# A change to a kernel

A Trainium2 kernel in Tile. Each change is traced through the code before it is run; then its result is given, and at the end why.

## The inputs

From the reference program:

~~~python
D_MODEL = 1024
BATCH = 1
SEQ = 512
DEPTH = 1
HEAD_DIM = 64
BLOCK = 128
EPS = 1e-6
NEG_INF = -1e30
SWA_Q_HEADS = 8
SWA_KV_HEADS = 2
SWA_WINDOW = 128
DIL_PATTERNS = ((128, 1), (512, 4), (2048, 16))
N_DIL = 3
DIL_HEADS = 4
SSM_GROUP = 16
SSM_GROUPS = 32
SSM_WIDTH = SSM_GROUP * SSM_GROUPS
SSM_STATE = 64
DT_MIN = 1e-3
DT_MAX = 1e-1
N_BRANCH = 3
FFN_DIM = 2816
CONV_WIDTH = 3
A_Q = SWA_Q_HEADS * HEAD_DIM
A_KV = SWA_KV_HEADS * HEAD_DIM
B_Q = N_DIL * DIL_HEADS * HEAD_DIM
B_KV = DIL_HEADS * HEAD_DIM
GATE_W = N_BRANCH * D_MODEL
IN_SPLITS = (A_Q, A_KV, A_KV, B_Q, B_KV, B_KV, SSM_WIDTH, GATE_W)
IN_WIDTH = A_Q + 2 * A_KV + B_Q + 2 * B_KV + SSM_WIDTH + GATE_W
kernel_name = "hybrid_swa_dilated_s5_gated_block"
~~~

The reference program's inputs, by name, type and shape:

~~~text
x: float32 [1, 512, 1024]
norm_mix: float32 [1, 1024]
w_in: float32 [1, 1024, 5632]
attn_sinks: float32 [1, 8]
ssm_lambda_re: float32 [1, 32, 64]
ssm_lambda_im: float32 [1, 32, 64]
ssm_log_dt: float32 [1, 32]
ssm_b_re: float32 [1, 32, 64, 16]
ssm_b_im: float32 [1, 32, 64, 16]
ssm_c_re: float32 [1, 32, 16, 64]
ssm_c_im: float32 [1, 32, 16, 64]
ssm_d: float32 [1, 512]
w_glu: float32 [1, 512, 512]
b_glu: float32 [1, 512]
w_branch_a: float32 [1, 512, 1024]
w_branch_b: float32 [1, 256, 1024]
w_branch_c: float32 [1, 512, 1024]
w_out: float32 [1, 1024, 1024]
norm_ffn: float32 [1, 1024]
w_up: float32 [1, 1024, 5632]
conv_w: float32 [1, 3, 5632]
conv_b: float32 [1, 5632]
w_down: float32 [1, 2816, 1024]
norm_final: float32 [1024]
~~~

## The kernel

This version passes the check below. Parts that the changes do not touch are left out, as marked.

~~~python
import math
from contextlib import ExitStack
import concourse.bass as bass
import concourse.tile as tile
from concourse import mybir
from concourse._compat import with_exitstack
from concourse.masks import make_identity
F32 = mybir.dt.float32
F32R = mybir.dt.float32r
I32 = mybir.dt.int32
AF = mybir.ActivationFunctionType
ALU = mybir.AluOpType
AX = mybir.AxisListType
T = 512
DM = 1024
KD = DM // 128
NT = T // 128
FF = 2816
NF = FF // 128
EPS = 1e-6
NEG = -1e30
SCALE = 0.125
C_QA, C_KA, C_VA, C_QD, C_KD, C_VD, C_U, C_G = 0, 512, 640, 768, 1536, 1792, 2048, 2560
# ... lines 24 to 30 left out
):
    nc = tc.nc
    V, S, G, PE, SY = nc.vector, nc.scalar, nc.gpsimd, nc.tensor, nc.sync
    ctx.enter_context(tc.manual_schedule())
    const = ctx.enter_context(tc.tile_pool(name="const", bufs=1))
    st = ctx.enter_context(tc.tile_pool(name="st", bufs=4))
    hp_ = ctx.enter_context(tc.tile_pool(name="hT", bufs=1))
    yp = ctx.enter_context(tc.tile_pool(name="y8k", bufs=3))
    sl = ctx.enter_context(tc.tile_pool(name="sl", bufs=46))
    dr = ctx.enter_context(tc.tile_pool(name="dr", bufs=2, space=bass.MemoryType.DRAM))
    psp = ctx.enter_context(tc.tile_pool(name="psp", bufs=2, space=bass.MemoryType.PSUM))
    PSB = {"mm": 2, "sc": 2, "pt": 2, "o": 2}
    def slot(shape, dt=F32, name="s"):
        return sl.tile(shape, dt, tag="s", name=name)
    def y8(shape, dt=F32, name="y"):
        return yp.tile(shape, dt, tag="y8", name=name)
    def bank(tag, shape=(128, 512), name=None):
        return psp.tile(list(shape), F32, tag=tag, bufs=PSB[tag], name=name or tag)
    def cst(shape, name, dt=F32):
        return const.tile(shape, dt, name=name)
    def copy_act(o, i, scale=None):
        if scale is None:
            S.activation(o, i, AF.Copy)
        else:
            S.activation(o, i, AF.Copy, scale=scale)
    class Chunk:
        def __init__(self, loads, pieces):
            self.loads, self.defs, self.p = loads, pieces, {}
            self.own = pieces[0][2] is not None
        def load(self):
            self.raw = st.tile([128, 2048], F32, tag="raw", bufs=2, name="raw")
            for dst, src in self.loads:
                SY.dma_start(dst(self.raw), src)
        def split(self, i, hi_eng=None, lo_eng=None):
            shape, pairs, mk = self.defs[i]
            hi, lo = (mk or piece)(shape, "whi"), (mk or piece)(shape, "wlo")
            for view, src in pairs:
                r = src(self.raw)
                if hi_eng is None:
                    copy_act(view(hi), r)
                else:
                    hi_eng.tensor_copy(view(hi), r)
                (lo_eng or V).tensor_tensor(view(lo), r, view(hi).bitcast(F32), op=ALU.subtract)
            self.p[i] = (hi, lo)
    def piece(shape, tag):
        return st.tile(shape, F32R, tag=tag, name=tag)
    def full(t):
        return t
    def cols(w, c0):
        def v(r):
            return r[:, :].rearrange("p (k n) -> p k n", n=256)
        c = Chunk([(v, w.rearrange("(k p) n -> p k n", p=128)[:, :, c0:c0 + 256])],
                  [([128, 4, 256], [(lambda t: t[:, :, :], lambda r, i=i: v(r)[:, 4 * i:4 * i + 4, :])], None)
                   for i in range(2)])
        c.get = lambda k, a: tuple(t[:, k % 4, a * 128:a * 128 + 128] for t in c.p[k // 4])
        return c
    def qcols(w, cc):
        def v(r):
            return r[:, :].rearrange("p (k g n) -> p k g n", g=2, n=128)
        def src(r, i, j):
            return v(r)[:, 4 * i:4 * i + 4].rearrange("p k g (j d) -> p k j g d", j=2)[:, :, j, :, :]
# ... lines 92 to 103 left out
        def v(r):
            return r[:, :].rearrange("p (k n) -> p k n", n=n)
# ... lines 106 to 108 left out
        def get(k, a):
            o = a * 128 % pc
            return tuple(t[:, k, o:o + 128] for t in c.p[a * 128 // pc])
# ... lines 112 to 114 left out
        def v(r):
            return r[:, 0:nk * 512].rearrange("p (k n) -> p k n", n=512)
# ... lines 117 to 124 left out
    def mm3(ps, w, xh, xl, first, last):
        wh, wl = w
        PE.matmul(ps, wh, xh, start=first, stop=False)
        PE.matmul(ps, wh, xl, start=False, stop=False)
        PE.matmul(ps, wl, xh, start=False, stop=last)
    def mm3m(ps, xh, xl, w, first, last):
        wh, wl = w
        PE.matmul(ps, xh, wh, start=first, stop=False)
        PE.matmul(ps, xh, wl, start=False, stop=False)
        PE.matmul(ps, xl, wh, start=False, stop=last)
    def tile_mm(ps, w, c, nk, act, o=slice(0, T)):
        for k in range(nk):
            xh, xl = act(k)
            mm3(ps[:, o], w.get(k, c), xh[:, o], xl[:, o], k == 0, k == nk - 1)
    units = []
    plan = {}
    def add(chunk, fn):
        units.append((chunk, fn))
        return len(units) - 1
    def before(u, *fns):
        plan.setdefault(u, []).extend(fns)
    def run(first, live):
        order, last, count = [], {}, {}
        for u, (c, _) in enumerate(units):
            if id(c) not in last:
                order.append(c)
            last[id(c)] = u
            count[id(c)] = count.get(id(c), 0) + 1
        state = {"loaded": 1, "live": live}
        done = [0] * len(order)
        done[0] = len(first.defs)
        def load_to(n):
            while state["loaded"] < min(n, len(order)):
                order[state["loaded"]].load()
                state["loaded"] += 1
        def split_to(ci, n):
            if ci >= len(order):
                return
            c = order[ci]
            while done[ci] < min(n, len(c.defs)):
                if not c.own:
                    if state["live"] == 4:
# ... lines 167 to 169 left out
                done[ci] += 1
            if done[ci] == len(c.defs):
                load_to(ci + 3)
        load_to(3)
        cur, used = -1, {}
        for u, (c, fn) in enumerate(units):
            ci = order.index(c)
            cur = max(cur, ci)
            split_to(ci, 99)
            assert done[ci] == len(c.defs)
            k = used[ci] = used.get(ci, 0) + 1
            if cur + 1 < len(order):
                split_to(cur + 1, -(-len(order[cur + 1].defs) * k // count[id(c)]))
            for f in plan.get(u, []):
                f()
            fn()
            if last[id(c)] == u and not c.own:
                state["live"] -= 4 if c is first else len(c.defs)
    mhalf = cst([128, 1], "mhalf")
    V.memset(mhalf, -0.5)
    warm = cst([128, 1], "warm")
    S.activation(warm, mhalf, AF.Tanh)
    ident = cst([128, 128], "ident")
    make_identity(nc, ident)
    xa = [y8([128, 2, DM], name=f"x{i}") for i in range(2)]
    def load_x(t):
        SY.dma_start(xa[t // 2][:, t % 2, :], x[0, t * 128:(t + 1) * 128, :])
    load_x(0)
    load_x(1)
    vrow = cst([20, 128], "vrow")
    SY.dma_start(vrow[0:8, :], norm_mix.rearrange("o (k p) -> (o k) p", p=128))
    SY.dma_start(vrow[8:16, :], norm_ffn.rearrange("o (k p) -> (o k) p", p=128))
    SY.dma_start(vrow[16:20, :], b_glu.rearrange("o (k p) -> (o k) p", p=128))
    cu = [cols(w_in[0], C_U + c * 256) for c in range(2)]
    cu[0].load()
    load_x(2)
    load_x(3)
    prow = cst([80, 128], "prow")
    V.memset(prow, 0.0)
    lrow = cst([80, 34], "lrow")
    SY.dma_start(prow[0:16, :], lam_re.rearrange("o (q g) p -> (o q) (g p)", g=2))
    SY.dma_start(prow[16:32, :], lam_im.rearrange("o (q g) p -> (o q) (g p)", g=2))
    SY.dma_start(lrow[32:48, 32:34], log_dt.rearrange("o (q g) -> (o q) g", g=2))
    SY.dma_start(lrow[64:80, 0:32], d_skip.rearrange("o (q c) -> (o q) c", c=32))
    cu[1].load()
    braw = [slot([128, 16, 16], name="braw") for _ in range(2)]
    for tl, src in zip(braw, (b_re, b_im)):
        SY.dma_start(tl, src.rearrange("o (q g) p h -> (o g p) q h", g=2))
    craw = [slot([128, 4, 2, 64], name="craw") for _ in range(2)]
    for tl, src in zip(craw, (c_re, c_im)):
        for d in range(2):
            SY.dma_start(tl[:, :, d, :], src.rearrange("o (a b) h p -> (o b h) a p", b=8))
    sink = cst([128, 8], "sink")
    SY.dma_start(sink, attn_sinks.to_broadcast([128, 8]))
    hT = [hp_.tile([128, KD, T], F32R, tag=n, name=n) for n in ("hTh", "hTl")]
    stat = cst([128, 32], "stat")
    def rstd_of(dst, ss):
        V.tensor_scalar(dst, ss, 1.0 / DM, EPS, op0=ALU.mult, op1=ALU.add)
        G.tensor_tensor(dst, dst, mhalf.to_broadcast(list(dst.shape)), op=ALU.pow)
    def to_hT(pair, xs, gcol, dst, tags, hook=lambda kk: None):
        for kk in range(KD // 2):
            pb = bank(tags[kk % len(tags)], (128, 2, 256), name="nt")
            for a in range(2):
                for t in range(2):
                    k = 2 * kk + a
                    PE.transpose(pb[:, a, t * 128:(t + 1) * 128], xs[t](k), ident)
            for a in range(2):
                k = 2 * kk + a
                o = slice(pair * 256, pair * 256 + 256)
                S.activation(dst[0][:, k, o], pb[:, a, :], AF.Copy, scale=gcol[:, k:k + 1])
                V.scalar_tensor_tensor(dst[1][:, k, o], pb[:, a, :], gcol[:, k:k + 1],
                                       dst[0][:, k, o].bitcast(F32), op0=ALU.mult, op1=ALU.subtract)
            hook(kk)
    vcol = cst([128, 20], "vcol")
    bglu_h = cst([128, 4], "bglu_h")
    def square1(t):
        junk = st.tile([128, DM], F32, tag="whi", name="junk")
        S.activation(junk, xa[t // 2][:, t % 2, :], AF.Square, accum_out=stat[:, t:t + 1])
    def scale1(t):
        xv = xa[t // 2][:, t % 2, :]
        rstd_of(stat[:, 4 + t:5 + t], stat[:, t:t + 1])
        V.tensor_scalar(xv, xv, stat[:, 4 + t:5 + t], None, op0=ALU.mult)
    def trans1(pair):
        to_hT(pair, [lambda k, i=i: xa[pair][:, i, k * 128:(k + 1) * 128] for i in range(2)], vcol[:, 0:8], hT,
              ("pt", "sc", "pt", "sc"))
    def h_act(k):
        return hT[0][:, k, :], hT[1][:, k, :]
    P0_, P1_ = slice(0, 256), slice(256, 512)
    uT = [None]
    ups = {}
    def u_first(c):
        for a in range(2):
            ups[c, a] = bank("mm" if c == 0 else "o")
            for wl in range(2):
                for k in range(KD):
                    w, (xh, xl) = cu[c].get(k, a), h_act(k)
                    if wl:
                        PE.matmul(ups[c, a][:, P0_], w[1], xh[:, P0_], start=False, stop=k == KD - 1)
                    else:
                        PE.matmul(ups[c, a][:, P0_], w[0], xh[:, P0_], start=k == 0, stop=False)
                        PE.matmul(ups[c, a][:, P0_], w[0], xl[:, P0_], start=False, stop=False)
    def u_second(c):
        if c == 0:
            uT[0] = y8([128, 4, T], name="uT")
        for a in range(2):
            tile_mm(ups[c, a], cu[c], a, KD, h_act, P1_)
            copy_act(uT[0][:, 2 * c + a, :], ups[c, a])
    maskA = cst([128, 256], "maskA")
    maskB = cst([128, 256], "maskB")
    mask2 = cst([128, 128], "mask2")
    nsink = cst([128, 8], "nsink")
    i32 = cst([128, 32], "i32")
    mod4 = cst([128, 4], "mod4")
    def masks_pool():
        G.memset(maskA, 0.0)
        G.memset(maskB, 0.0)
        for m_, strict in ((maskA, 1), (maskB, 0)):
            G.affine_select(out=m_[:, 128:256], in_=m_[:, 128:256], pattern=[[-1, 128]], base=0,
                            channel_multiplier=1, compare_op=ALU.is_ge, fill=NEG)
            G.affine_select(out=m_[:, 0:128], in_=m_[:, 0:128], pattern=[[1, 128]], base=-strict,
                            channel_multiplier=-1, compare_op=ALU.is_ge, fill=NEG)
    def masks_dve():
        V.tensor_reduce(mod4, ident[:, :].rearrange("p (a b) -> p b a", b=4), axis=AX.X, op=ALU.add)
        V.tensor_scalar(mod4, mod4, -1.0, -NEG, op0=ALU.add, op1=ALU.mult)
        V.tensor_tensor(mask2[:, :].rearrange("p (a b) -> p a b", b=4),
                        maskB[:, 128:256].rearrange("p (a b) -> p a b", b=4),
                        mod4[:, None, :].to_broadcast([128, 32, 4]), op=ALU.min)
        V.tensor_scalar(nsink, sink, -1.0, None, op0=ALU.mult)
        V.tensor_reduce(i32, ident[:, :].rearrange("p (b c) -> p c b", c=32), axis=AX.X, op=ALU.add)
    cnt = [0]
    def tiny(n=16, dt=F32):
        cnt[0] += 1
        return cst([128, n], f"t{cnt[0]}", dt)[:, :]
    def ts(o, i, s1, op0, s2=None, op1=None):
        if op1 is None:
            V.tensor_scalar(o, i, s1, None, op0=op0)
        else:
            V.tensor_scalar(o, i, s1, s2, op0=op0, op1=op1)
        return o
    def stt(o, a, s, b, op0, op1):
        V.scalar_tensor_tensor(o, a, s, b, op0=op0, op1=op1)
        return o
    def tt(o, a, b, op, eng=None):
        (eng or V).tensor_tensor(o, a, b, op=op)
        return o
    MUL, ADD, SUB = ALU.mult, ALU.add, ALU.subtract
    MAGIC = 12582912.0
    def exact_exp(o, i):
        c = ts(tiny(), i, -87.0, ALU.max, 88.0, ALU.min)
        k = ts(tiny(), c, 1.0 / math.log(2.0), MUL, MAGIC, ADD)
        ts(k, k, MAGIC, SUB)
        r = stt(tiny(), k, -0.693359375, c, MUL, ADD)
        stt(r, k, 2.12194440e-4, r, MUL, ADD)
        p = ts(tiny(), r, 1.0 / 5040.0, MUL)
        for f in (720.0, 120.0, 24.0, 6.0, 2.0, 1.0):
            stt(p, p, 1.0 / f, r, ADD, MUL)
        e = tiny(dt=I32)
        ts(e, k, 127.0, ADD, 8388608.0, MUL)
        return stt(o, p, 1.0, e.bitcast(F32), ADD, MUL)
    def exact_sincos(sn, cs, th):
        k = ts(tiny(), th, 2.0 / math.pi, MUL, MAGIC, ADD)
        ts(k, k, MAGIC, SUB)
        r = stt(tiny(), k, -1.5703125, th, MUL, ADD)
        stt(r, k, -4.837512969970703125e-4, r, MUL, ADD)
        stt(r, k, -7.549789948768648e-8, r, MUL, ADD)
        r2 = tt(tiny(), r, r, MUL)
        s = ts(tiny(), r2, -1.9515295891e-4, MUL)
        stt(s, s, 8.3321608736e-3, r2, ADD, MUL)
        stt(s, s, -1.6666654611e-1, r2, ADD, MUL)
        stt(s, s, 1.0, r, ADD, MUL)
        c = ts(tiny(), r2, 2.443315711809948e-5, MUL)
        stt(c, c, -1.388731625493765e-3, r2, ADD, MUL)
        stt(c, c, 4.166664568298827e-2, r2, ADD, MUL)
        stt(c, c, -0.5, r2, ADD, MUL)
        ts(c, c, 1.0, ADD)
        f = ts(tiny(), k, 0.25, MUL, -0.375, ADD)
        ts(f, f, MAGIC, ADD)
        ts(f, f, MAGIC, SUB)
        q = stt(tiny(), f, -4.0, k, MUL, ADD)
        e1, e2, e3 = (ts(tiny(), q, float(v), ALU.is_equal) for v in (1, 2, 3))
        odd = tt(tiny(), e1, e3, ADD)
        even = ts(tiny(), odd, -1.0, MUL, 1.0, ADD)
        sg = tt(tiny(), e2, e3, ADD)
        ts(sg, sg, -2.0, MUL, 1.0, ADD)
        cg = tt(tiny(), e1, e2, ADD)
        ts(cg, cg, -2.0, MUL, 1.0, ADD)
        a, b = tt(tiny(), s, even, MUL), tt(tiny(), c, odd, MUL)
        tt(a, a, b, ADD)
        tt(sn, a, sg, MUL)
        a, b = tt(tiny(), c, even, MUL), tt(tiny(), s, odd, MUL)
        tt(a, a, b, ADD)
        tt(cs, a, cg, MUL)
    def cmul(o, a, b, t, eng=None):
        tt(t[0], a[0], b[0], MUL, eng)
        tt(t[1], a[1], b[1], MUL, eng)
        tt(t[2], a[0], b[1], MUL, eng)
        tt(t[3], a[1], b[0], MUL, eng)
        tt(o[0], t[0], t[1], SUB, eng)
        tt(o[1], t[2], t[3], ADD, eng)
    pcol = cst([128, 80], "pcol")
    lr, li, ld, dcol = pcol[:, 0:16], pcol[:, 16:32], pcol[:, 32:48], pcol[:, 64:80]
    dt_, mag, sn, cs, ar, ai, fr, fi, mag4 = (tiny() for _ in range(9))
    W, Vw, V0, V0b, DI, eb, ea = [], [], [], [], [], [], []
    def bc(v):
        return v[:, :, None].to_broadcast([128, 16, 16])
    def ssm_exp():
        V.tensor_copy(prow[32:48, :].rearrange("q (g p) -> q g p", g=2),
                      lrow[32:48, 32:34, None].to_broadcast([16, 2, 64]))
        V.tensor_copy(prow[64:80, :].rearrange("q (b c) -> q b c", b=4),
                      lrow[64:80, None, 0:32].to_broadcast([16, 4, 32]))
        pp = bank("pt")
        PE.transpose(pp[:, 0:80], prow, ident[0:80, 0:80])
        V.tensor_copy(pcol, pp[:, 0:80])
        exact_exp(dt_, ld)
        exact_exp(mag, tt(tiny(), lr, dt_, MUL))
    def ssm_trig():
        exact_sincos(sn, cs, tt(tiny(), li, dt_, MUL))
        tt(ar, mag, cs, MUL)
        tt(ai, mag, sn, MUL)
        ct = [tiny() for _ in range(4)]
        def csq(a):
            o = (tiny(), tiny())
            cmul(o, a, a, ct, G)
            return o
        pw = [csq(csq((cs, sn)))]
        for _ in range(6):
            pw.append(csq(pw[-1]))
        te, ta = slot([128, 2, 16, 16], name="eb"), slot([128, 2, 16, 8], name="ea")
        tc_ = slot([128, 4, 16, 8], name="esc")
        eb.extend(te[:, i] for i in range(2))
        ea.extend(ta[:, i] for i in range(2))
        for tab, lv, p0 in ((eb, 4, 0), (ea, 3, 4)):
            G.memset(tab[0][:, :, 0:1], 1.0)
            G.memset(tab[1][:, :, 0:1], 0.0)
            for l in range(lv):
                n = 1 << l
                p = [v[:, :, None].to_broadcast([128, 16, n]) for v in pw[p0 + l]]
                cmul([tab[i][:, :, n:2 * n] for i in range(2)], [tab[i][:, :, 0:n] for i in range(2)], p,
                     [tc_[:, i, :, 0:n] for i in range(4)], G)
    wt = []
    def ssm_b():
        nr = ts(tiny(), ar, -1.0, ADD)
        den = tt(tiny(), lr, lr, MUL)
        tmp = tt(tiny(), li, li, MUL)
        tt(den, den, tmp, ADD)
        V.reciprocal(den, den)
        tt(fr, nr, lr, MUL)
        tt(fi, ai, lr, MUL)
        tt(tmp, ai, li, MUL)
        tt(fr, fr, tmp, ADD)
        tt(fr, fr, den, MUL)
        tmp2 = tt(tiny(), nr, li, MUL)
        tt(fi, fi, tmp2, SUB)
        tt(fi, fi, den, MUL)
        tt(mag4, mag, mag, MUL)
        tt(mag4, mag4, mag4, MUL)
        W.append(y8([128, 2, 4, 16, 16], name="W"))
        wt.extend(slot([128, 2, 16, 16], name="wt") for _ in range(2))
        cmul([W[0][:, i, 3] for i in range(2)], [b[:, :, :] for b in braw], [bc(fr), bc(fi)],
             [t[:, i] for t in wt for i in range(2)])
    def ssm_bpow(tau):
        cmul([W[0][:, i, tau] for i in range(2)], [W[0][:, i, tau + 1] for i in range(2)], [bc(ar), bc(ai)],
             [t[:, i] for t in wt for i in range(2)])
    def ssm_c():
        v0 = slot([128, 2, 16, 16], name="V0")
        for i in range(2):
            pb = bank("pt")
            for a in range(4):
                PE.transpose(pb[:, a * 128:(a + 1) * 128], craw[i][:, a].rearrange("r d p -> r (d p)"), ident)
            pbv = pb[:, :].rearrange("p (q g h) -> p q g h", g=2, h=16)
            for g in range(2):
                copy_act(v0[64 * g:64 * g + 64, i], pbv[64 * g:64 * g + 64, :, g, :])
        V0.extend(v0[:, i] for i in range(2))
        DI.append(slot([128, 16, 32], name="DI"))
        tt(DI[0], i32[:, None, :].to_broadcast([128, 16, 32]), dcol[:, :, None].to_broadcast([128, 16, 32]), MUL)
        for i in range(2):
            V0b.append(slot([128, 16, 2, 16], name="V0b"))
            G.memset(V0b[i], 0.0)
            for g in range(2):
                p = slice(64 * g, 64 * g + 64)
                copy_act(V0b[i][p, :, g, :], V0[i][p], scale=None if i == 0 else -1.0)
    def ssm_cpow():
        Vw.append(y8([128, 2, 4, 16, 16], name="Vw"))
        vt = [slot([128, 2, 16, 16], name="vt") for _ in range(2)]
        prev = V0
        for k in range(4):
            nxt = [Vw[0][:, i, k] for i in range(2)]
            cmul(nxt, prev, [bc(ar), bc(ai)], [t[:, i] for t in vt for i in range(2)], G)
            prev = nxt
    BD, INJ, OB, TZ, US = {}, {}, {}, {}, {}
    def expand(dst, src, j, scale=None):
        G.memset(dst, 0.0)
        for g in range(2):
            p = slice(64 * g, 64 * g + 64)
            copy_act(dst[p, :, :, g, :], src[p].rearrange("p k (t j) h -> p t k j h", j=4)[:, :, :, j, :], scale=scale)
    def ssm_bd(j):
        BD[j] = [slot([128, 4, 4, 2, 16], name="bd") for _ in range(2)]
        for i in range(2):
            expand(BD[j][i], W[0][:, i], j)
        US[j] = slot([128, 4, 128], name="us")
        for tau in range(4):
            V.tensor_copy(US[j][32 * tau:32 * tau + 32],
                          uT[0][32 * j:32 * j + 32].rearrange("p t (c a) -> p t c a", a=4)[:, :, :, tau])
    def ssm_inj(j):
        bd = BD.pop(j)
        INJ[j] = [slot([128, 4, 128], name="inj") for _ in range(2)]
        for i in range(2):
            pb = bank("pt")
            for t in range(4):
                PE.transpose(pb[:, t * 128:(t + 1) * 128],
                             bd[i][:, t].rearrange("p k g h -> p (k g h)"), ident)
            copy_act(INJ[j][i][:, :, :], pb[:, :].rearrange("p (t c) -> p t c", t=4))
        pk = bank("o", (128, 4, 32))
        for t in range(4):
            for i in range(2):
                PE.matmul(pk[:, t, :], bd[i][:, t].rearrange("p k g h -> p (k g h)"),
                          V0b[i][:, 4 * t + j].rearrange("p g h -> p (g h)"), start=(i == 0), stop=(i == 1))
        tz = TZ[j] = slot([128, 4, 4, 32], name="tz")
        G.memset(tz, 0.0)
        for ti in range(4):
            for to in range(ti, 4):
                b = 3 - (to - ti)
                o = tz[32 * ti:32 * ti + 32, :, to, :]
                if to == ti:
                    tt(o, pk[96:128, :, :], DI[0][96:128].rearrange("p (t j) c -> p t j c", j=4)[:, :, j, :], ADD)
                else:
                    copy_act(o, pk[32 * b:32 * b + 32, :, :])
    def ssm_ob(j):
        OB[j] = [slot([128, 4, 4, 2, 16], name="ob") for _ in range(2)]
        for i in range(2):
            expand(OB[j][i], Vw[0][:, i], j, None if i == 0 else -1.0)
    yS = []
    Es, Xs, A4s = {}, {}, {}
    def ssm_e(j):
        def v(tab):
            return tab.rearrange("p (t j) b -> p t j b", j=4)[:, :, j, :]
        b = [v(t)[:, :, None, :].to_broadcast([128, 4, 8, 16]) for t in eb]
        a = [v(t)[:, :, :, None].to_broadcast([128, 4, 8, 16]) for t in ea]
        E = [slot([128, 4, 8, 16], name="E") for _ in range(2)]
        t0 = slot([128, 4, 8, 16], name="et")
        tt(E[0], b[0], a[0], MUL, G)
        tt(t0, b[1], a[1], MUL, G)
        tt(E[0], E[0], t0, SUB, G)
        tt(E[1], b[0], a[1], MUL, G)
        tt(t0, b[1], a[0], MUL, G)
        tt(E[1], E[1], t0, ADD, G)
        Es[j] = [e[:, :, :, :].rearrange("p t a b -> p (t a b)") for e in E]
        A4s[j] = slot([128, 4, 128], name="a4")
        V.tensor_copy(A4s[j], mag4.rearrange("p (t j) -> p t j", j=4)[:, :, j:j + 1].to_broadcast([128, 4, 128]))
        V.memset(A4s[j][:, :, 0:1], 0.0)
    def ssm_m1(j):
# ... lines 521 to 536 left out
        V.tensor_tensor_scan(a, a4, zr, 0.0, op0=MUL, op1=ADD)
        V.tensor_tensor_scan(b, a4, zi, 0.0, op0=MUL, op1=ADD)
        X = [slot([128, 4, 128], name="X") for _ in range(2)]
        x3 = slot([128, 512], name="xt")[:, :]
        def sh(v):
            return v.rearrange("p (t c) -> p t c", c=128)[:, :, 0:127]
# ... lines 543 to 551 left out
    def ssm_m2(j):
# ... lines 553 to 555 left out
        py = bank("o", (128, 4, 128))
# ... lines 557 to 561 left out
        for tau in range(4):
# ... lines 563 to 565 left out
            else:
                copy_act(o, py[32 * tau:32 * tau + 32])
    def to_nat(src, name, strided=False):
        pb = bank("pt")
        v = src[:, :].rearrange("p (i r) -> p r i", r=4) if strided else src[:, :].rearrange("p (b i) -> p b i", b=4)
# ... lines 571 to 576 left out
    def proj_unit(chunk, a, key):
        def fn():
            ps = bank("mm")
            tile_mm(ps, chunk, a, KD, h_act)
            proj[key] = slot([128, T], name="pj")
            copy_act(proj[key], ps)
        return add(chunk, fn)
    ya = []
    VA = []
    def attn_a(i):
        nk = 1 if i == 0 else 2
        k0 = 0 if i == 0 else (i - 1) * 128
        mx, nm, l, es = (cst([128, 8], f"{n}{i}") for n in ("mxA", "nmA", "lA", "esA"))
        kA = proj["kA"]
        P = {}
        for jp in range(2):
            pb = [bank("sc", (128, 2, 256)) for _ in range(2)]
            for a in range(2):
                for g in range(2):
                    p = slice(64 * g, 64 * g + 64)
                    PE.matmul(pb[g][:, a, 0:nk * 128], proj["qA", 2 * jp + a][p, i * 128:i * 128 + 128],
                              kA[p, k0:k0 + nk * 128], start=True, stop=True)
            for g in range(2):
                sm = slot([128, 2, 256], name="smA")
                for a in range(2):
                    h = g * 4 + 2 * jp + a
                    P[h] = sm[:, a, 0:nk * 128]
                    V.tensor_tensor_reduce(out=P[h], in0=pb[g][:, a, 0:nk * 128],
                                           in1=maskA[:, 256 - nk * 128:256], scale=1.0, scalar=-3e38,
                                           op0=ADD, op1=ALU.max, accum_out=mx[:, h:h + 1])
            if jp == 0:
                yield
        stt(nm, mx, -SCALE, nsink, MUL, ALU.min)
        tt(es, sink, nm, ADD)
        S.activation(es, es, AF.Exp)
        for h in range(8):
            S.activation(P[h], P[h], AF.Exp, bias=nm[:, h:h + 1], scale=SCALE, accum_out=l[:, h:h + 1])
        tt(l, l, es, ADD)
        V.reciprocal(l, l)
        for h in range(8):
            ts(P[h], P[h], l[:, h:h + 1], MUL)
        yield
        if not ya:
            ya.extend(y8([128, 4, T], F32R, name=f"ya{n}") for n in range(2))
        po = bank("o")
        for kb in range(nk):
            pTs = []
            for g in range(2):
                pb = bank("pt")
                for j in range(4):
                    PE.transpose(pb[:, j * 128:(j + 1) * 128], P[g * 4 + j][:, kb * 128:(kb + 1) * 128], ident)
                pT = slot([128, T], name="pTA")
                copy_act(pT, pb)
                pTs.append(pT)
            yield
            for g in range(2):
                PE.matmul(po[64 * g:64 * g + 64, :], VA[0][:, k0 // 128 + kb, 64 * g:64 * g + 64], pTs[g],
                          start=(kb == 0), stop=(kb == nk - 1), skip_group_check=True)
        pov = po[:, :].rearrange("p (j q) -> p j q", j=4)
        o = slice(i * 128, i * 128 + 128)
        copy_act(ya[0][:, :, o], pov)
        tt(ya[1][:, :, o], pov, ya[0][:, :, o].bitcast(F32), SUB)
        yield
    zh, zl, yc = {}, {}, []
    GC = math.sqrt(2.0 / math.pi)
# ... lines 642 to 651 left out
    def glu_unit(chunk, t):
        def fn():
            if not yc:
                yc.extend(y8([128, 4, T], F32R, name=f"yc{i}") for i in range(2))
            ps = bank("mm")
            tile_mm(ps, chunk, t, 4, lambda k: (zh[k], zl[k]))
            a = slot([128, T], name="gl")
            S.activation(a, ps, AF.Tanh, bias=bglu_h[:, t:t + 1], scale=0.25)
            stt(a, a, 1.0, yS[0][:, t, :], ADD, MUL)
            copy_act(yc[0][:, t, :], a, scale=0.25)
            stt(yc[1][:, t, :], a, 0.25, yc[0][:, t, :].bitcast(F32), MUL, SUB)
        return add(chunk, fn)
    yb = {}
    VB = {}
    def r4(v):
        return v.rearrange("p (i r) -> p r i", r=4)
    def attn_b(hp):
# ... lines 669 to 700 left out
        d1 = dr.tile([T, 4], F32, tag="d1", name="d1")
        nlp = cst([128, 4, 2, 2], f"nlpB{hp}")
        SQ = G
# ... lines 704 to 745 left out
        d2 = dr.tile([T, 2], F32, tag="d2", name="d2")
# ... lines 747 to 796 left out
    m, th = {}, {}
    def gate_unit(chunk, a, b, d):
        def fn():
            ps = bank("mm")
            tile_mm(ps, chunk, a, KD, h_act)
            t = slot([128, T], name="th")
            S.activation(t, ps, AF.Tanh, scale=0.5)
            if b == 0:
                m[d] = t
            else:
                th[b, d] = t
        return add(chunk, fn)
    def gate_chunks(b):
        return [cols(w_in[0], C_G + b * DM + c * 256) for c in range(4)]
    mh, ml = {}, {}
    def branch_unit(chunk, a, nk, act, b, d):
        def fn():
            ps = bank("mm")
            tile_mm(ps, chunk, a, nk, act)
            if b == 0:
                stt(m[d], m[d], 1.0, ps, ADD, MUL)
                return
            t = th.pop((b, d))
            stt(t, t, 1.0, ps, ADD, MUL)
            tt(m[d], m[d], t, ADD, G if b == 1 else V)
            if b == 2:
                mh[d], ml[d] = slot([128, T], F32R, name="mh"), slot([128, T], F32R, name="ml")
                copy_act(mh[d], m[d], scale=0.5)
                stt(ml[d], m[d], 0.5, mh[d][:, :].bitcast(F32), MUL, SUB)
        return add(chunk, fn)
    def branch_units(nk, loads, act, b):
        n = 2048 // nk
        us_ = []
        for c in range(DM // n):
            ch = rows(nk, n, loads(c * n, n))
            for a in range(n // 128):
                us_.append(branch_unit(ch, a, nk, act, b, c * (n // 128) + a))
        return us_
    x1 = []
    acc = {}
    ssq, fss = cst([128, 16], "ssq"), cst([128, 16], "fss")
    xs = {}
    h2 = []
    def h2_act(k):
        return h2[0][:, k, :], h2[1][:, k, :]
    def residual(t, half, ps, sq):
        o = slice(half * 512, half * 512 + 512)
        v = x1[t // 2][:, t % 2, o]
        tt(v, v, ps, ADD)
        S.activation(ps, v, AF.Square, accum_out=sq[:, half * 4 + t:half * 4 + t + 1])
    def rms(t, sq):
# ... lines 848 to 850 left out
        return r
    def out_unit(chunk, pair, half, ci, last):
        def fn():
            if not x1:
                x1.extend(y8([128, 2, DM], name=f"x1{i}") for i in range(2))
                for t in range(NT):
                    SY.dma_start(x1[t // 2][:, t % 2, :], x[0, t * 128:(t + 1) * 128, :])
            toks = (2 * pair, 2 * pair + 1)
            first = ci == (0 if half == 0 else 0)
            order = [(t, k) for k in range(4) for t in toks]
            if first:
                for t in toks:
                    acc[t] = bank(("sc", "o") [half] if pair == 0 else ("sc", "mm")[half], name="acc")
            if ci == 1:
                order = [(t, k) for t in toks for k in range(4)]
            for t, k in order:
                kk = ci * 4 + k
                o = slice(t * 128, t * 128 + 128)
                mm3m(acc[t], mh[kk][:, o], ml[kk][:, o], chunk.get(k), kk == 0, kk == KD - 1)
                if kk == KD - 1:
                    residual(t, half, acc[t], ssq)
                    if last:
                        r = rms(t, ssq)
                        xs[t] = [slot([128, 512], name="xs") for _ in range(2)]
                        for hf in range(2):
                            ts(xs[t][hf], x1[t // 2][:, t % 2, hf * 512:hf * 512 + 512], r, MUL)
        return fn
    def norm2(pair):
        if not h2:
            h2.extend(hp_.tile([128, KD, T], F32R, tag=n, name=n + "2") for n in ("hTh", "hTl"))
        to_hT(pair, [lambda k, x_=xs[2 * pair + i]: x_[k // 4][:, k % 4 * 128:k % 4 * 128 + 128] for i in range(2)],
              vcol[:, 8:16], h2, ("pt", "pt"))
    cpar = cst([128, 4, NF * 2], "cpar")
    cws = []
    def conv_load():
        for i in range(2):
            cws.append(slot([88, 128], name="cw"))
            for a in range(2):
                k = 2 * i + a
                src = conv_w[0, k] if k < 3 else conv_b[0]
                SY.dma_start(cws[i][44 * a:44 * a + 44, :], src.rearrange("(k p) -> k p", p=128))
    def conv_params():
        for i in range(2):
            pb = bank("pt")
            PE.transpose(pb[:, 0:88], cws[i], ident[0:88, 0:88])
            V.tensor_copy(cpar[:, 2 * i:2 * i + 2, :].rearrange("p a k -> p (a k)"), pb[:, 0:88])
    def conv(dst, ps, f):
        S.activation(dst, ps, AF.Identity, bias=cpar[:, 3, f:f + 1], scale=cpar[:, 2, f:f + 1])
        stt(dst[:, 1:T], ps[:, 0:T - 1], cpar[:, 1, f:f + 1], dst[:, 1:T], MUL, ADD)
        stt(dst[:, 2:T], ps[:, 0:T - 2], cpar[:, 0, f:f + 1], dst[:, 2:T], MUL, ADD)
    gh, gl, cc = {}, {}, {}
    fps = {}
    def up_use(c, a, val):
        ps = fps.pop((c, a, val))
        if c not in cc:
            cc[c] = y8([128, 4, T], name="cc")
# ... lines 907 to 916 left out
        copy_act(gh[f], v)
        tt(gl[f], v, gh[f][:, :].bitcast(F32), SUB)
    def up_unit(chunk, c, a, val, o, tag):
        def fn():
            if o.start == 0:
                fps[c, a, val] = bank(tag, name="up")
            tile_mm(fps[c, a, val], chunk, a, KD, h2_act, o)
            if o.stop == T:
                up_use(c, a, val)
        return fn
    gfin = []
    def load_gfin():
        gfin.append(hp_.tile([128, DM], F32, tag="hTh", name="gfin"))
        SY.dma_start(gfin[0], norm_final[None, :].to_broadcast([128, DM]))
    DTAG = (("mm", "mm", "o", "o"), ("sc", "sc", "pt", "pt"))
    def down_unit(chunk, half, k0, n):
        def fn():
            if k0 == 0:
                for t in range(NT):
                    acc[t] = bank(DTAG[half][t], name="acc")
            order = [(t, k) for k in range(n) for t in range(NT)]
            if k0 + n == NF:
                order = [(t, k) for t in range(NT) for k in range(n)]
            for t, k in order:
                o = slice(t * 128, t * 128 + 128)
                kk = k0 + k
                mm3m(acc[t], gh[kk][:, o], gl[kk][:, o], chunk.get(k), kk == 0, kk == NF - 1)
                if kk == NF - 1:
                    residual(t, half, acc[t], fss)
                    if half == 1:
                        r = rms(t, fss)
                        row = x1[t // 2][:, t % 2, :]
                        for hf in range(2):
                            o = slice(hf * 512, hf * 512 + 512)
                            stt(row[:, o], row[:, o], r, gfin[0][:, o], MUL, MUL)
                            SY.dma_start(out[0, t * 128:(t + 1) * 128, o], row[:, o])
        return fn
    masks_pool()
    wup = bank("o", name="wup")
    for i in range(44):
        PE.transpose(wup[:, 0:128], ident, ident)
    square1(0)
    scale1(0)
    square1(1)
    scale1(1)
    pv = bank("o")
    PE.transpose(pv[:, 0:20], vrow, ident[0:20, 0:20])
    V.tensor_copy(vcol, pv[:, 0:20])
    V.tensor_scalar(bglu_h, vcol[:, 16:20], 0.5, None, op0=ALU.mult)
    cu[0].split(0, None, G)
    trans1(0)
    cu[0].split(1, V, V)
    square1(2)
    square1(3)
    u_first(0)
    scale1(2)
    scale1(3)
    cu[1].split(0, V, G)
    cu[1].split(1, V, G)
    trans1(1)
    masks_dve()
    u_first(1)
    u_second(0)
    add(cu[1], lambda: u_second(1))
    for c in range(2):
        ch = qcols(w_in[0], c)
        for a in range(2):
            proj_unit(ch, a, ("qA", 2 * c + a))
    ch = cols(w_in[0], C_KA)
# ... lines 986 to 995 left out
    def loads_a(c0, n):
        v = w_branch_a[0].rearrange("(g j d) n -> g d j n", g=2, j=4)
        return [(lambda r, g=g: r[64 * g:64 * g + 64, :, :], v[g][:, :, c0:c0 + n]) for g in range(2)]
# ... lines 999 to 1015 left out
    branch_units(4, lambda c0, n: [(lambda r: r, wc[:, :, c0:c0 + n])],
                 lambda k: (yc[0][:, k, :], yc[1][:, k, :]), 2)
    u_out = len(units)
    mk = lambda shape, tag: slot(shape, F32R, name="wo")
    ko = [krows(w_out[0], 4 * (i % 2), 4, 512 * (i // 2), mk if i < 2 else None) for i in range(4)]
    for pair, half, last in ((0, 0, False), (0, 1, True), (1, 1, False), (1, 0, True)):
        for ci in range(2):
            add(ko[2 * half + ci], out_unit(ko[2 * half + ci], pair, half, ci, last))
    u_up = len(units)
    for c in range(NF // 2):
        cg, cv = cols(w_up[0], c * 256), cols(w_up[0], FF + c * 256)
        for o in ((P0_, P1_) if c == 0 else (slice(0, T),)):
            for val, ch in enumerate((cg, cv)):
                for a in range(2):
                    add(ch, up_unit(ch, c, a, val, o, ("mm", "o")[val]))
    u_down = len(units)
    for half in range(2):
        k0 = 0
        for n in (2, 4, 4, 4, 4, 4):
            ch = krows(w_down[0], k0, n, half * 512)
            add(ch, down_unit(ch, half, k0, n))
            k0 += n
    def st_(g):
        return lambda: next(g)
    A = [attn_a(i) for i in range(4)]
    B = [attn_b(i) for i in range(2)]
    before(0, ssm_exp)
    before(0, ssm_trig)
    before(0, ssm_b, ssm_c)
    before(1, lambda: ssm_bpow(2), ssm_cpow)
    before(2, lambda: ssm_bpow(1), lambda: ssm_bpow(0))
    before(3, lambda: ssm_bd(0))
    before(4, lambda: ssm_inj(0), lambda: ssm_bd(1), lambda: ssm_e(0))
    before(5, lambda: ssm_inj(1), lambda: ssm_bd(2), lambda: ssm_ob(0))
    before(6, lambda: ssm_inj(2), lambda: ssm_bd(3), lambda: ssm_m1(0), lambda: ssm_e(1))
    before(7, lambda: ssm_inj(3), st_(A[0]), lambda: ssm_ob(1))
    before(8, lambda: VA.append(to_nat(proj["vA"], "VA")), st_(A[0]), lambda: ssm_ob(2), lambda: ssm_ob(3))
    before(9, lambda: ssm_m2(0), lambda: ssm_m1(1), lambda: ssm_e(2))
    before(10, st_(A[0]), st_(A[1]))
    before(11, st_(A[0]), st_(A[1]))
# ... lines 1056 to 1064 left out
    before(21, st_(A[3]), lambda: gelu(1), lambda: VB.setdefault(0, [to_nat(proj["vB", 0], "VB0")]))
    before(22, lambda: gelu(2), lambda: VB[0].append(to_nat(proj["vB", 0], "VB1", True)))
    before(23, lambda: gelu(3), lambda: VB.setdefault(1, [to_nat(proj["vB", 1], "VB0")]))
    before(24, lambda: VB[1].append(to_nat(proj["vB", 1], "VB1", True)))
    for u, h in ((25, 0), (27, 0), (29, 0), (31, 0), (33, 1), (35, 1), (36, 0), (37, 1), (38, 1), (39, 0), (40, 0),
                 (41, 0), (41, 1), (42, 0), (43, 1), (44, 1), (45, 1), (46, 1)):
# ... lines 1071 to 1077 left out
_INS = ['x', 'norm_mix', 'w_in', 'attn_sinks', 'ssm_lambda_re', 'ssm_lambda_im', 'ssm_log_dt', 'ssm_b_re',
        'ssm_b_im', 'ssm_c_re', 'ssm_c_im', 'ssm_d', 'w_glu', 'b_glu', 'w_branch_a', 'w_branch_b', 'w_branch_c',
        'w_out', 'norm_ffn', 'w_up', 'conv_w', 'conv_b', 'w_down', 'norm_final']
_OUTS = [((1, 512, 1024), 'float32')]
def kernel(**inputs):
# ... lines 1083 to 1086 left out
    from concourse.bass_utils import run_bass_kernel_spmd as _run
    nc = _bacc.Bacc("TRN2", target_bir_lowering=False, num_devices=1)
    arrays, args = {}, []
    for name in _INS:
        a = _np.ascontiguousarray(inputs[name])
        arrays[f"in_{name}_dram"] = a
        args.append(nc.dram_tensor(f"in_{name}_dram", a.shape, _mybir.dt.from_np(a.dtype), kind="ExternalInput").ap())
    for i, (shape, dtype) in enumerate(_OUTS):
        dt = _mybir.dt.from_np(_np.dtype(dtype))
        args.append(nc.dram_tensor(f"out_{i}_dram", shape, dt, kind="ExternalOutput").ap())
    with _tile.TileContext(nc) as tc:
# ... lines 1098 to 1101 left out
~~~

## The check

Each version is built for the chip and then run in the instruction-level simulator with its race detector on. The run must end, and the outputs must be finite and agree with the reference within bounds. A version can fail by a data race, a semaphore race, a deadlock, NaN or inf, wrong values, a read of memory that it has not written, or a refusal by the build. The simulator fills memory that was never written with NaN and refuses most reads of bytes that still belong to an earlier tile. Tile gives a tile its slot at its first write; tiles of one tag take their slots in the order in which the code first writes them, while other ready work may be reordered; a deadlock over slots is found when the kernel is built. The race detector takes semaphore waits and drains, with what follows from them, as order. Queue order serves between TensorE's matmuls and transposes, except in the row-tile case below; on another engine it does not order a compute instruction's write after an earlier compute instruction's read, whatever the distance. It also counts as data races, when nothing orders them, two engines on one PSUM bank and 32-partition quadrant, reads included; two matmuls from different row tiles of one tiling mode into one bank and quadrant; and two Pool instructions in which different Q7 cores both read or both write the same 16 partitions, the cores being counted from each operand's start partition. A wait on an engine's compute instruction covers its earlier compute instructions. Most reads of SBUF or PSUM bytes last written under another tensor's name are refused, padding included.

## Change 1, to the kernel above

~~~diff
--- before.py
+++ after.py
@@ -185,6 +185,28 @@
             fn()
             if last[id(c)] == u and not c.own:
                 state["live"] -= 4 if c is first else len(c.defs)
+    queue = []
+    deferring = [False]
+    def emit(fn):
+        if deferring[0]:
+            queue.append(fn)
+        else:
+            fn()
+    def pump(n):
+        for _ in range(min(n, len(queue))):
+            queue.pop(0)()
+    def ts(o, i, s1, op0, s2=None, op1=None):
+        if op1 is None:
+            emit(lambda: V.tensor_scalar(o, i, s1, None, op0=op0))
+        else:
+            emit(lambda: V.tensor_scalar(o, i, s1, s2, op0=op0, op1=op1))
+        return o
+    def stt(o, a, s, b, op0, op1):
+        emit(lambda: V.scalar_tensor_tensor(o, a, s, b, op0=op0, op1=op1))
+        return o
+    def tt(o, a, b, op, eng=None):
+        emit(lambda: (eng or V).tensor_tensor(o, a, b, op=op))
+        return o
     mhalf = cst([128, 1], "mhalf")
     V.memset(mhalf, -0.5)
     warm = cst([128, 1], "warm")
@@ -196,22 +218,24 @@
         SY.dma_start(xa[t // 2][:, t % 2, :], x[0, t * 128:(t + 1) * 128, :])
     load_x(0)
     load_x(1)
-    vrow = cst([20, 128], "vrow")
-    SY.dma_start(vrow[0:8, :], norm_mix.rearrange("o (k p) -> (o k) p", p=128))
-    SY.dma_start(vrow[8:16, :], norm_ffn.rearrange("o (k p) -> (o k) p", p=128))
-    SY.dma_start(vrow[16:20, :], b_glu.rearrange("o (k p) -> (o k) p", p=128))
+    vrow = cst([8, 128], "vrow")
+    SY.dma_start(vrow, norm_mix.rearrange("o (k p) -> (o k) p", p=128))
     cu = [cols(w_in[0], C_U + c * 256) for c in range(2)]
     cu[0].load()
+    prow = cst([48, 128], "prow")
+    lrow = cst([48, 2], "lrow")
+    SY.dma_start(prow[0:16, :], lam_re.rearrange("o (q g) p -> (o q) (g p)", g=2))
+    SY.dma_start(prow[16:32, :], lam_im.rearrange("o (q g) p -> (o q) (g p)", g=2))
+    SY.dma_start(lrow[32:48, :], log_dt.rearrange("o (q g) -> (o q) g", g=2))
     load_x(2)
     load_x(3)
-    prow = cst([80, 128], "prow")
-    V.memset(prow, 0.0)
-    lrow = cst([80, 34], "lrow")
-    SY.dma_start(prow[0:16, :], lam_re.rearrange("o (q g) p -> (o q) (g p)", g=2))
-    SY.dma_start(prow[16:32, :], lam_im.rearrange("o (q g) p -> (o q) (g p)", g=2))
-    SY.dma_start(lrow[32:48, 32:34], log_dt.rearrange("o (q g) -> (o q) g", g=2))
-    SY.dma_start(lrow[64:80, 0:32], d_skip.rearrange("o (q c) -> (o q) c", c=32))
     cu[1].load()
+    vrow2 = cst([48, 128], "vrow2")
+    drow = cst([48, 32], "drow")
+    V.memset(vrow2, 0.0)
+    SY.dma_start(vrow2[0:8, :], norm_ffn.rearrange("o (k p) -> (o k) p", p=128))
+    SY.dma_start(vrow2[8:12, :], b_glu.rearrange("o (k p) -> (o k) p", p=128))
+    SY.dma_start(drow[32:48, :], d_skip.rearrange("o (q c) -> (o q) c", c=32))
     braw = [slot([128, 16, 16], name="braw") for _ in range(2)]
     for tl, src in zip(braw, (b_re, b_im)):
         SY.dma_start(tl, src.rearrange("o (q g) p h -> (o g p) q h", g=2))
@@ -240,7 +264,8 @@
                 V.scalar_tensor_tensor(dst[1][:, k, o], pb[:, a, :], gcol[:, k:k + 1],
                                        dst[0][:, k, o].bitcast(F32), op0=ALU.mult, op1=ALU.subtract)
             hook(kk)
-    vcol = cst([128, 20], "vcol")
+    vcol = cst([128, 8], "vcol")
+    vcol2 = cst([128, 48], "vcol2")
     bglu_h = cst([128, 4], "bglu_h")
     def square1(t):
         junk = st.tile([128, DM], F32, tag="whi", name="junk")
@@ -249,9 +274,9 @@
         xv = xa[t // 2][:, t % 2, :]
         rstd_of(stat[:, 4 + t:5 + t], stat[:, t:t + 1])
         V.tensor_scalar(xv, xv, stat[:, 4 + t:5 + t], None, op0=ALU.mult)
-    def trans1(pair):
+    def trans1(pair, hook):
         to_hT(pair, [lambda k, i=i: xa[pair][:, i, k * 128:(k + 1) * 128] for i in range(2)], vcol[:, 0:8], hT,
-              ("pt", "sc", "pt", "sc"))
+              ("pt", "sc", "pt", "sc"), hook)
     def h_act(k):
         return hT[0][:, k, :], hT[1][:, k, :]
     P0_, P1_ = slice(0, 256), slice(256, 512)
@@ -300,40 +325,31 @@
     def tiny(n=16, dt=F32):
         cnt[0] += 1
         return cst([128, n], f"t{cnt[0]}", dt)[:, :]
-    def ts(o, i, s1, op0, s2=None, op1=None):
-        if op1 is None:
-            V.tensor_scalar(o, i, s1, None, op0=op0)
-        else:
-            V.tensor_scalar(o, i, s1, s2, op0=op0, op1=op1)
-        return o
-    def stt(o, a, s, b, op0, op1):
-        V.scalar_tensor_tensor(o, a, s, b, op0=op0, op1=op1)
-        return o
-    def tt(o, a, b, op, eng=None):
-        (eng or V).tensor_tensor(o, a, b, op=op)
-        return o
     MUL, ADD, SUB = ALU.mult, ALU.add, ALU.subtract
     MAGIC = 12582912.0
+    ex = [tiny() for _ in range(4)]
+    exi = tiny(dt=I32)
     def exact_exp(o, i):
-        c = ts(tiny(), i, -87.0, ALU.max, 88.0, ALU.min)
-        k = ts(tiny(), c, 1.0 / math.log(2.0), MUL, MAGIC, ADD)
+        c, k, r, p = ex
+        ts(c, i, -87.0, ALU.max, 88.0, ALU.min)
+        ts(k, c, 1.0 / math.log(2.0), MUL, MAGIC, ADD)
         ts(k, k, MAGIC, SUB)
-        r = stt(tiny(), k, -0.693359375, c, MUL, ADD)
+        stt(r, k, -0.693359375, c, MUL, ADD)
         stt(r, k, 2.12194440e-4, r, MUL, ADD)
-        p = ts(tiny(), r, 1.0 / 5040.0, MUL)
+        ts(p, r, 1.0 / 5040.0, MUL)
         for f in (720.0, 120.0, 24.0, 6.0, 2.0, 1.0):
             stt(p, p, 1.0 / f, r, ADD, MUL)
-        e = tiny(dt=I32)
-        ts(e, k, 127.0, ADD, 8388608.0, MUL)
-        return stt(o, p, 1.0, e.bitcast(F32), ADD, MUL)
+        ts(exi, k, 127.0, ADD, 8388608.0, MUL)
+        return stt(o, p, 1.0, exi.bitcast(F32), ADD, MUL)
     def exact_sincos(sn, cs, th):
-        k = ts(tiny(), th, 2.0 / math.pi, MUL, MAGIC, ADD)
+        k, r, r2, s = ex
+        ts(k, th, 2.0 / math.pi, MUL, MAGIC, ADD)
         ts(k, k, MAGIC, SUB)
-        r = stt(tiny(), k, -1.5703125, th, MUL, ADD)
+        stt(r, k, -1.5703125, th, MUL, ADD)
         stt(r, k, -4.837512969970703125e-4, r, MUL, ADD)
         stt(r, k, -7.549789948768648e-8, r, MUL, ADD)
-        r2 = tt(tiny(), r, r, MUL)
-        s = ts(tiny(), r2, -1.9515295891e-4, MUL)
+        tt(r2, r, r, MUL)
+        ts(s, r2, -1.9515295891e-4, MUL)
         stt(s, s, 8.3321608736e-3, r2, ADD, MUL)
         stt(s, s, -1.6666654611e-1, r2, ADD, MUL)
         stt(s, s, 1.0, r, ADD, MUL)
@@ -366,26 +382,49 @@
         tt(t[3], a[1], b[0], MUL, eng)
         tt(o[0], t[0], t[1], SUB, eng)
         tt(o[1], t[2], t[3], ADD, eng)
-    pcol = cst([128, 80], "pcol")
-    lr, li, ld, dcol = pcol[:, 0:16], pcol[:, 16:32], pcol[:, 32:48], pcol[:, 64:80]
+    pcol = cst([128, 48], "pcol")
+    lr, li, ld, dcol = pcol[:, 0:16], pcol[:, 16:32], pcol[:, 32:48], vcol2[:, 32:48]
     dt_, mag, sn, cs, ar, ai, fr, fi, mag4 = (tiny() for _ in range(9))
     W, Vw, V0, V0b, DI, eb, ea = [], [], [], [], [], [], []
     def bc(v):
         return v[:, :, None].to_broadcast([128, 16, 16])
-    def ssm_exp():
+    def ssm_cols():
         V.tensor_copy(prow[32:48, :].rearrange("q (g p) -> q g p", g=2),
-                      lrow[32:48, 32:34, None].to_broadcast([16, 2, 64]))
-        V.tensor_copy(prow[64:80, :].rearrange("q (b c) -> q b c", b=4),
-                      lrow[64:80, None, 0:32].to_broadcast([16, 4, 32]))
+                      lrow[32:48, :, None].to_broadcast([16, 2, 64]))
+        pp = bank("o")
+        PE.transpose(pp[:, 0:48], prow, ident[0:48, 0:48])
+        V.tensor_copy(pcol, pp[:, 0:48])
+    def ssm_cols2():
+        V.tensor_copy(vrow2[32:48, :].rearrange("q (b c) -> q b c", b=4),
+                      drow[32:48, None, :].to_broadcast([16, 4, 32]))
         pp = bank("pt")
-        PE.transpose(pp[:, 0:80], prow, ident[0:80, 0:80])
-        V.tensor_copy(pcol, pp[:, 0:80])
+        PE.transpose(pp[:, 0:48], vrow2, ident[0:48, 0:48])
+        V.tensor_copy(vcol2, pp[:, 0:48])
+        V.tensor_scalar(bglu_h, vcol2[:, 8:12], 0.5, None, op0=ALU.mult)
+    def ssm_scalars():
+        deferring[0] = True
         exact_exp(dt_, ld)
         exact_exp(mag, tt(tiny(), lr, dt_, MUL))
-    def ssm_trig():
         exact_sincos(sn, cs, tt(tiny(), li, dt_, MUL))
         tt(ar, mag, cs, MUL)
         tt(ai, mag, sn, MUL)
+        nr = ts(tiny(), ar, -1.0, ADD)
+        den = tt(tiny(), lr, lr, MUL)
+        tmp = tt(tiny(), li, li, MUL)
+        tt(den, den, tmp, ADD)
+        emit(lambda: V.reciprocal(den, den))
+        tt(fr, nr, lr, MUL)
+        tt(fi, ai, lr, MUL)
+        tt(tmp, ai, li, MUL)
+        tt(fr, fr, tmp, ADD)
+        tt(fr, fr, den, MUL)
+        tmp2 = tt(tiny(), nr, li, MUL)
+        tt(fi, fi, tmp2, SUB)
+        tt(fi, fi, den, MUL)
+        tt(mag4, mag, mag, MUL)
+        tt(mag4, mag4, mag4, MUL)
+        deferring[0] = False
+    def ssm_phase():
         ct = [tiny() for _ in range(4)]
         def csq(a):
             o = (tiny(), tiny())
@@ -408,28 +447,15 @@
                      [tc_[:, i, :, 0:n] for i in range(4)], G)
     wt = []
     def ssm_b():
-        nr = ts(tiny(), ar, -1.0, ADD)
-        den = tt(tiny(), lr, lr, MUL)
-        tmp = tt(tiny(), li, li, MUL)
-        tt(den, den, tmp, ADD)
-        V.reciprocal(den, den)
-        tt(fr, nr, lr, MUL)
-        tt(fi, ai, lr, MUL)
-        tt(tmp, ai, li, MUL)
-        tt(fr, fr, tmp, ADD)
-        tt(fr, fr, den, MUL)
-        tmp2 = tt(tiny(), nr, li, MUL)
-        tt(fi, fi, tmp2, SUB)
-        tt(fi, fi, den, MUL)
-        tt(mag4, mag, mag, MUL)
-        tt(mag4, mag4, mag4, MUL)
+        deferring[0] = True
         W.append(y8([128, 2, 4, 16, 16], name="W"))
         wt.extend(slot([128, 2, 16, 16], name="wt") for _ in range(2))
         cmul([W[0][:, i, 3] for i in range(2)], [b[:, :, :] for b in braw], [bc(fr), bc(fi)],
              [t[:, i] for t in wt for i in range(2)])
-    def ssm_bpow(tau):
-        cmul([W[0][:, i, tau] for i in range(2)], [W[0][:, i, tau + 1] for i in range(2)], [bc(ar), bc(ai)],
-             [t[:, i] for t in wt for i in range(2)])
+        for tau in (2, 1, 0):
+            cmul([W[0][:, i, tau] for i in range(2)], [W[0][:, i, tau + 1] for i in range(2)], [bc(ar), bc(ai)],
+                 [t[:, i] for t in wt for i in range(2)])
+        deferring[0] = False
     def ssm_c():
         v0 = slot([128, 2, 16, 16], name="V0")
         for i in range(2):
@@ -443,8 +469,6 @@
         DI.append(slot([128, 16, 32], name="DI"))
         tt(DI[0], i32[:, None, :].to_broadcast([128, 16, 32]), dcol[:, :, None].to_broadcast([128, 16, 32]), MUL)
         for i in range(2):
-            V0b.append(slot([128, 16, 2, 16], name="V0b"))
-            G.memset(V0b[i], 0.0)
             for g in range(2):
                 p = slice(64 * g, 64 * g + 64)
                 copy_act(V0b[i][p, :, g, :], V0[i][p], scale=None if i == 0 else -1.0)
@@ -879,7 +903,7 @@
         if not h2:
             h2.extend(hp_.tile([128, KD, T], F32R, tag=n, name=n + "2") for n in ("hTh", "hTl"))
         to_hT(pair, [lambda k, x_=xs[2 * pair + i]: x_[k // 4][:, k % 4 * 128:k % 4 * 128 + 128] for i in range(2)],
-              vcol[:, 8:16], h2, ("pt", "pt"))
+              vcol2[:, 0:8], h2, ("pt", "pt"))
     cpar = cst([128, 4, NF * 2], "cpar")
     cws = []
     def conv_load():
@@ -951,7 +975,6 @@
                             stt(row[:, o], row[:, o], r, gfin[0][:, o], MUL, MUL)
                             SY.dma_start(out[0, t * 128:(t + 1) * 128, o], row[:, o])
         return fn
-    masks_pool()
     wup = bank("o", name="wup")
     for i in range(44):
         PE.transpose(wup[:, 0:128], ident, ident)
@@ -959,21 +982,29 @@
     scale1(0)
     square1(1)
     scale1(1)
+    masks_pool()
+    for i in range(2):
+        V0b.append(slot([128, 16, 2, 16], name="V0b"))
+        G.memset(V0b[i], 0.0)
     pv = bank("o")
-    PE.transpose(pv[:, 0:20], vrow, ident[0:20, 0:20])
-    V.tensor_copy(vcol, pv[:, 0:20])
-    V.tensor_scalar(bglu_h, vcol[:, 16:20], 0.5, None, op0=ALU.mult)
+    PE.transpose(pv[:, 0:8], vrow, ident[0:8, 0:8])
+    V.tensor_copy(vcol, pv[:, 0:8])
+    ssm_scalars()
     cu[0].split(0, None, G)
-    trans1(0)
+    trans1(0, lambda kk: (ssm_cols() if kk == 1 else None, pump(10) if kk > 1 else None))
     cu[0].split(1, V, V)
     square1(2)
     square1(3)
+    pump(4)
     u_first(0)
     scale1(2)
+    pump(6)
     scale1(3)
+    pump(6)
     cu[1].split(0, V, G)
     cu[1].split(1, V, G)
-    trans1(1)
+    pump(16)
+    trans1(1, lambda kk: pump(8))
     masks_dve()
     u_first(1)
     u_second(0)
@@ -1039,11 +1070,9 @@
         return lambda: next(g)
     A = [attn_a(i) for i in range(4)]
     B = [attn_b(i) for i in range(2)]
-    before(0, ssm_exp)
-    before(0, ssm_trig)
-    before(0, ssm_b, ssm_c)
-    before(1, lambda: ssm_bpow(2), ssm_cpow)
-    before(2, lambda: ssm_bpow(1), lambda: ssm_bpow(0))
+    before(0, ssm_cols2, lambda: pump(99), ssm_c, ssm_b, lambda: pump(6), ssm_cpow)
+    before(1, lambda: pump(9))
+    before(2, lambda: pump(9), ssm_phase)
     before(3, lambda: ssm_bd(0))
     before(4, lambda: ssm_inj(0), lambda: ssm_bd(1), lambda: ssm_e(0))
     before(5, lambda: ssm_inj(1), lambda: ssm_bd(2), lambda: ssm_ob(0))
~~~

### Trace

1. Hunks in order.
 - `queue`, `deferring`, `emit` and `pump` are added; `ts`, `stt` and `tt` move up and go through `emit`.
 - `vrow` is [8,128]; `prow` becomes [48,128] and loses its memset; `lrow` is [48,2]; their DMAs move up. New `vrow2` [48,128] and `drow` [48,32].
 - `vcol` shrinks to 8 columns; `vcol2` [128,48] is new; `trans1` takes a hook.
 - - `exact_exp` and `exact_sincos` share scratch `ex` (four tiles); both `exact_exp` calls use `exi`.
 - `pcol` is 48 wide; `dcol` is `vcol2[:, 32:48]`. `ssm_exp` becomes `ssm_cols` (bank tag "o"), `ssm_cols2` (tag "pt") and `ssm_scalars`; `ssm_trig` becomes `ssm_phase`.
 - `ssm_b` defers the W[3] product and the three `ssm_bpow` steps.
 - `V0b` is allocated and zeroed in the prologue; `masks_pool` moves after `scale1(1)`.
 - `norm2` reads `vcol2[:, 0:8]`; the prologue and `before(0..2)` gain pumps.

2. Do the lambdas capture stale values? Each lambda queued by `ts`, `stt` or `tt` closes over the parameters of its own call, and the one for the reciprocal over the local `den`, so the loop `for f in (720.0, ...)` computes `1.0 / f` before the call. Views such as `bc(fr)` are built at queue time but name fixed tiles. Nothing is rebound later, so each entry keeps its own operands.

3. How long is the first queue? `exact_exp`: c, k, k, r, r, p are 6, the loop 6, `exi` 1, the result 1, making 14. The sequence is 14, product 1, exp 14, product 1, giving 30. `exact_sincos`: k 2, r 3, r2 1, s 4, c 5, f 3, q 1, e 3, odd and even 2, sg 2, cg 2, sine 4, cosine 4, giving 36 and a running 66. `ar` and `ai` make 68. The nr to mag4 part adds 15: nr, den, tmp, den, reciprocal, fr, fi, tmp, fr, fr, tmp2, fi, fi, mag4, mag4. Total 83.

4. Are they all issued before a consumer? In `trans1(0)`, kk=0 does nothing, kk=1 runs `ssm_cols`, and kk=2 and kk=3 pump 10 each: 20. Then 4+6+6+16 gives 52, and `trans1(1)` pumps 8 at each of four kk, which empties the remaining 31. `before(0)` also has `lambda: pump(99)` ahead of `ssm_c`. The first entry reads `ld`, a part of `pcol`; `V.tensor_copy(pcol, pp[:, 0:48])` is issued at kk=1, the first pump at kk=2. No queued operand is read early.

5. The second queue holds 4 products of 6, so 24. `before(0)` pumps 6 (W[3]), `before(1)` 9, `before(2)` 9: 24. The first reader of W outside the queue is `ssm_bd(0)` in `before(3)`. `ssm_c` runs before `ssm_b` sets the flag, so its `tt(DI[0], ...)` is immediate. `ssm_b` clears the flag before returning, so `ssm_cpow` and `ssm_phase` issue directly. `ssm_phase` reads `cs` and `sn`, drained earlier, and `ssm_e(0)` reads its tables in `before(4)`. This closes.

6. Does shared scratch clobber a live value? In the second exp, `ex` roles repeat in queue order. In sincos, k takes the old c, r the old k, r2 the old r and s the old p. The last read of p and `exi` is the instruction that writes `mag`, and it is queued before all of sincos. Write after read on the Vector engine: the first sincos write needs `th`, produced after the `mag` instruction, and a wait on `th` covers everything earlier on that engine. Between the two exps, the new c needs the product, which needs `dt_`, the last result of the first exp. So each reuse follows a data wait. `c` in sincos is still its own `tiny()`.

7. Is `prow` fully written without its memset? Rows 0:16 come from `lam_re`, 16:32 from `lam_im`, 32:48 from the copy of `lrow[32:48, :, None]`, [16,2,64]. All 48 rows and 128 columns are covered before `PE.transpose(pp[:, 0:48], prow, ident[0:48, 0:48])`. `lrow` rows 0:32 are never read. `vrow2` is zeroed, then takes rows 0:8, 8:12 and 32:48; the read of all 48 finds no gap. `drow` is read only at 32:48, the rows its DMA writes. Start partitions 0 and 32, with input and output alike, are plain.

8. Do the columns line up? Transposed `vrow2` gives columns 0:8 for `norm_ffn`, 8:12 for `b_glu` and 32:48 for `d_skip`. `bglu_h` reads 8:12, `norm2` 0:8, `dcol` 32:48. `vcol` 0:8 is `norm_mix`, used by `trans1`. `ssm_cols2` is the first entry of `before(0)`, ahead of `ssm_c` and of every glu unit and `norm2`.

9. Bank tag "o" has two slots: `wup`, `pv`, then `pp` in `wup`'s slot, then the two `ups[1, a]`. `pp` is a 48-row transpose after 128-row ones on one bank, so does anything besides queue order separate them? `V.tensor_copy(vcol, pv[:, 0:8])` waits on a TensorE instruction later than `wup`; the `prow` copy follows it on the Vector engine, and the transpose waits on that copy. The order holds by waits. The Trainium skill's PSUM page makes concurrent access by two engines to a bank and quadrant an error; each bank here is read only after its transpose, and `ups[1, a]` come after the copies out of `pv` and `pp`. `ssm_cols2` uses "pt", copied out before reuse.

10. Slots of "y8" (3): x0, x1, uT, W, Vw. `uT` is first written in `u_second(0)`, W in `pump(6)`, Vw in `ssm_cpow` after it; x0 and x1 end with the transposes. No cycle appears. In "s" (46), the early `V0b` adds 2 beside braw 2 and craw 2; then V0, DI, wt 2, vt 2, later the tables 3 and four query tiles, far below 46. `V0b` lives on as it did, so later peaks do not grow from it.

11. `V0b` is zeroed on Pool from partition 0, and `ssm_c` copies into it by ScalarE much later under the same tile, an overlap that Tile tracks. The Pool work of `masks_pool` starts at partition 0 throughout, so a core meets only its own partitions. Masks are still written before `masks_dve`.

12. SP order: the `vrow2` DMAs wait on a Vector memset that itself waits on nothing late, and the two `raw` loads fit bufs=2. No loop of waits forms.

13. Space: `vrow2` +512, `drow` +128, `vcol2` +192, against `lrow` -128, `vcol` -48, `pcol` -128, and 14 scratch tiles replaced by 5 (-576). The net is about -48 bytes per partition, so no growth matters.

14. Lines of `run`, `split_to`, `rms`, `gelu`, `ssm_m1` and others are left out; nothing printed suggests that they use a removed name.

15. No fault was found. The riskiest new access is the deferred reading of `pcol` and the later reading of `ar`, `fr` and W; it is closed by `ssm_cols()` at kk=1 ahead of the first pump, by `pump(99)`, and by the 6+9+9 count. The forecast is that the version passes.

Verdict before the run: it passes the check (chance of passing: 90 in 100).

### Result

The version passed the check.

## Why change 1 passed

A near version deadlocked:

~~~text
DeadlockException: Deadlock detected!
Tile raw_718 (needed by I-719, InstDMACopy from kernel.py::63) is waiting for a slot of tag 'raw' (without tag= or offset=, a tile's tag is its name) of pool 'st' (bufs=2); all of that tag's slots are held by raw_588, raw_591.
Tile o_595 (needed by I-596, InstMatmult from kernel.py::401) is waiting for a slot of tag 'o' (without tag= or offset=, a tile's tag is its name) of pool 'psp' (bufs=2); all of that tag's slots are held by o_487, o_512.
If the tiles on a line above must be live at the same time, raise bufs= for their tag or give some of them another tag.
  line 1126, in kernel: with _tile.TileContext(nc) as tc:
~~~

From that version to this one:

~~~diff
--- before.py
+++ after.py
@@ -398,5 +398,5 @@
         V.tensor_copy(vrow2[32:48, :].rearrange("q (b c) -> q b c", b=4),
                       drow[32:48, None, :].to_broadcast([16, 4, 32]))
-        pp = bank("o")
+        pp = bank("pt")
         PE.transpose(pp[:, 0:48], vrow2, ident[0:48, 0:48])
         V.tensor_copy(vcol2, pp[:, 0:48])
~~~

The fragile place is the PSUM tag of `ssm_cols2`, the first entry of `before(0, ssm_cols2, ...)`. `run` calls `for f in plan.get(u, []): f()` before `fn()`, and unit 0's `fn` is `u_second(1)`. At that moment `u_first(1)` has filled both "o" slots: `ups[c, a] = bank("mm" if c == 0 else "o")` with a = 0 and 1. Each is released only after `copy_act(uT[0][:, 2 * c + a, :], ups[c, a])`, which is written later, in `u_second(1)`. `pp = bank("pt")` avoids that queue: the earlier "pt" tiles come from `to_hT` and are read out there.

The near version had `pp = bank("o")`. Its message says that o_595 waits for tag "o" (bufs=2), held by o_487 and o_512, likely the two `ups[1, a]`. Their release stands behind the transpose that waits. The wait of raw_718 is likely a consequence: the consumers of the two held `raw` tiles come later. The rule comes from the message, the stated slot rule and `tc.manual_schedule()`: tiles of one tag take slots in written order and each engine keeps the written order, so a tile must not need a slot whose release stands behind the instruction that waits for it. `ssm_cols` safely uses "o", because it runs in `trans1(0)`, before `u_first(1)`.

The deferred arithmetic also holds: 83 entries are drained before `ssm_c`, and 24 by 6 + 9 + 9.

On a chip. No chip run of this version is shown, and a pass in the simulator leaves that open.

The trace in hindsight. The forecast was right. Steps 3 to 5 decided the queue, and recounting gives the same numbers: 83 entries, 52 pumped before `trans1(1)`, 31 left for its 32; then 24 entries against 6 + 9 + 9. Step 13's net of -48 bytes also recounts. 

Step 9 noted that `ssm_cols2` uses "pt" but did not ask whether "o" was full at that point, so the tightest margin was passed over, and step 15 ranked the deferred reads as riskiest instead. The pass settles the simulator's doubts on scratch reuse and on `prow` without its memset, and the build's on the slots. Step 14 named lines that are left out.

To carry over. When a helper that takes a PSUM bank is moved to a new point in the written order, list the earlier tiles of its tag whose last access, read or write, is written after the new tile's first write, and check that they are fewer than the tag's `bufs`.
